# A change to a kernel

A Trainium2 kernel in raw Bass. Each change is traced through the code before it is run; then its result is given, and at the end why.

## The inputs

From the reference program:

~~~python
D_MODEL = 1024
BATCH = 1
SEQ = 256
DEPTH = 2
A_HEADS = 8
A_HEAD_DIM = 64
A_WIDTH = A_HEADS * A_HEAD_DIM
DILATED_PATTERNS = ((128, 1), (512, 4), (2048, 16))
A_HALF_STEPS = 64
A_BLOCK = 64
REL_BUCKETS = 32
REL_MAX_DISTANCE = 1024
B_HEADS = 4
B_KEY_DIM = 128
B_VAL_DIM = 256
B_K_WIDTH = B_HEADS * B_KEY_DIM
B_V_WIDTH = B_HEADS * B_VAL_DIM
B_GATE_RANK = 16
B_GATE_NORMALIZER = 16.0
C_HEADS = 12
C_HEAD_DIM = 128
C_WIDTH = C_HEADS * C_HEAD_DIM
MIX_WIDTH = A_WIDTH + B_V_WIDTH
AB_IN_WIDTH = 3 * A_WIDTH + 2 * B_K_WIDTH + B_V_WIDTH + 2 * B_GATE_RANK + MIX_WIDTH
C_IN_WIDTH = 5 * C_WIDTH
CHUNK = 32
N_EVEN = (DEPTH + 1) // 2
N_ODD = DEPTH // 2
NORM_EPS = 1e-5
DEEPNORM_ALPHA = (2 * DEPTH) ** 0.25
DEEPNORM_BETA = (8 * DEPTH) ** -0.25
DN_HEADS = 8
DN_DK = 64
DN_DV = 64
DN_CHUNK = 64
CONV_W = 4
DN_QKV = DN_HEADS * (2 * DN_DK + DN_DV)
NSA_HEADS = 8
NSA_GROUPS = 2
NSA_HPG = NSA_HEADS // NSA_GROUPS
NSA_DH = 64
CMP_LEN = 32
CMP_STRIDE = 16
SEL_LEN = 64
def setup_inputs(seed=0):
    out = dict(first_inputs(seed))
    for name, value in second_inputs(seed + 1).items():
        if name != "x":
            out[name + "_2"] = value
    return out
def setup_inputs(seed=0):
    import zlib
    import numpy as np
    out = dict(_drawn_inputs(seed))
    spreads = {}
    factors = {'gla_gate_up': 2.699,
     'gla_gate_bias': 4.956,
     'gla_norm': 7.85,
     'hgrn_lower_bounds': 8.0,
     'hgrn_norm': 8.0,
     'rel_bias': 8.0,
     'b_ada_2': 3.366,
     'norm_mix_2': 2.7,
     'dn_norm_2': 6.5,
     'cmp_pos_2': 7.676,
     'q_norm_2': 8.0,
     'k_norm_2': 8.0,
     'norm_ffn_2': 4.588}
    for name, (base, spread) in spreads.items():
        noise = np.random.default_rng([zlib.crc32(name.encode()), seed]).standard_normal(out[name].shape)
        drawn = base * np.exp(spread * noise) if base else spread * noise
        out[name] = jnp.asarray(drawn.astype(out[name].dtype))
    for name, factor in factors.items():
        out[name] = (out[name] * factor).astype(out[name].dtype)
    return out
~~~

## The kernel

This version passes the check below. Parts that the changes do not touch are left out, as marked.

~~~python
from contextlib import ExitStack
import numpy as np
import concourse.bass as bass
from concourse import mybir
F32 = mybir.dt.float32
I32 = mybir.dt.int32
U8 = mybir.dt.uint8
U32 = mybir.dt.uint32
ALU = mybir.AluOpType
ACT = mybir.ActivationFunctionType
AX = mybir.AxisListType
P = 128
S = 256
NT = S // P
D = 1024
# ... lines 16 to 18 left out
B_HEADS, B_VAL = 4, 256
C_HEADS, C_VAL = 12, 128
CHUNK = 32
NCH = S // CHUNK
# ... lines 23 to 29 left out
REL_BUCKETS = 32
# ... lines 31 to 47 left out
def t5_bucket(rel):
    half = REL_BUCKETS // 2
    exact = half // 2
    n = np.abs(rel)
    large = exact + (np.log(np.maximum(n, 1) / exact) / np.log(REL_MAX / exact) * (half - exact)).astype(np.int32)
    large = np.minimum(large, half - 1)
    return np.where(rel > 0, half, 0) + np.where(n < exact, n, large)
C_ID, C_SCAN, C_CAUSAL, C_FREQ, C_CMPM, C_CMPB, C_TRI, C_ROW4, C_EXP, C_BLK = 0, 128, 640, 896, 928, 960, 992, 1120, 1136, 1144
C_BEFORE, C_ONE, C_SLOT = C_BLK + P, C_BLK + 2 * P, C_BLK + 3 * P
C_FLOATS = C_SLOT + P
# ... lines 58 to 60 left out
def constants():
# ... lines 62 to 66 left out
    f[:, C_SCAN:C_SCAN + S] = t % CHUNK != 0
    f[:, C_SCAN + S:C_SCAN + 2 * S] = t % CHUNK != CHUNK - 1
# ... lines 69 to 80 left out
    for j in range(4):
        f[:, C_ROW4 + j] = p[:, 0] // CHUNK == j
    f[:, C_EXP:C_EXP + N_EXP] = np.arange(N_EXP)
    same = p // CHUNK == c // CHUNK
# ... lines 85 to 102 left out
def network(nc, I, const_f, const_m, const_hot, const_times, out, upto=9):
    ctx = ExitStack()
    with ctx:
# ... lines 106 to 108 left out
        def sem(name):
            if name not in sems:
                sems[name] = ctx.enter_context(nc.semaphore(name))
            return sems[name]
# ... lines 113 to 116 left out
        MODB = sb("MODB", [P, 3 * D])
        ROW = sb("ROW", [P, 2 * D])
        CF = sb("CF", [P, C_FLOATS])
# ... lines 120 to 125 left out
        PSA = ctx.enter_context(nc.psum_tensor("PSA", [P, 2, 1024], F32))
        PSB = ctx.enter_context(nc.psum_tensor("PSB", [P, 4, 512], F32))
        SCR = RING[:, MIX_SLOTS * SLOT:SLOTS * SLOT]
        SM = SCR[:, 9728:10240].rearrange("p (d t) -> p d t", d=2)
        lrT = SCR[0:16, 10240:10752].rearrange("p (d t) -> p d t", d=2)
        up_w = SCR[0:16, 10752:11776].rearrange("p (d f) -> p d f", d=2)
        squares = SCR[:, 11776:12032]
        lr_w = SCR[:, 12032:12288].rearrange("p (k n) -> p k n", k=KC)
        bias_dram = nc.dram_tensor("bias_by_distance", [A_HEADS, DIST], F32, kind="Internal")
        ident = CF[:, C_ID:C_ID + P]
        at = [0]
        def keep(n):
            at[0] += n
            assert at[0] <= 1664
            return small[:, at[0] - n:at[0]]
# ... lines 141 to 155 left out
        def columns(w, c0, n, slot=None):
# ... lines 157 to 246 left out
        def take(act, n, dst, func=ACT.Copy, scale=1.0, cols=512, tokens=True):
# ... lines 248 to 250 left out
            act.activation(dst, src, func, scale=scale).then_inc(sem("pair_taken"), 1)
# ... lines 252 to 254 left out
        def pe_turn(pe, src, n_chunks, name):
            for g in range(n_chunks // 2):
# ... lines 257 to 260 left out
                for j in range(2):
                    for t in range(NT):
                        mm = pe.transpose(PSB[:, k % 4, S * j + P * t:S * j + P * t + P],
                                          src[:, t, P * (2 * g + j):P * (2 * g + j) + P], ident)
# ... lines 265 to 277 left out
        def pe_attention(pe, base, heads, qT, kT, v, out_at, causal, fresh=True):
# ... lines 279 to 289 left out
            for h in range(heads):
                i = base + h
                if h + 1 < heads:
# ... lines 293 to 296 left out
                for t in range(NT):
                    for c in range(t + 1 if causal else NT):
                        mm = pe.transpose(PSB[:, 2 + i % 2, S * c + P * t:S * c + P * t + P],
                                          s_buf[i % 2][:, t, P * c:P * c + P], ident)
# ... lines 301 to 308 left out
        def act_attention(act, base, heads, causal, sums, fresh=True):
            for h in range(heads):
                i = base + h
                act.wait_ge(sem("att_scored"), i + 1)
                for t in range(NT):
                    w = P * (t + 1) if causal else S
                    e = act.activation(s_buf[i % 2][:, t, 0:w], s_buf[i % 2][:, t, 0:w], ACT.Exp,
                                       bias=amx[i % 8][:, t:t + 1], accum_out=sums[:, t * heads + h:t * heads + h + 1])
# ... lines 317 to 320 left out
                if causal:
                    act.activation(p_buf[i % 2][:, 0, :], PSB[:, 2 + i % 2, 0:S], ACT.Copy)
                    e = act.activation(p_buf[i % 2][:, 1, P:S], PSB[:, 2 + i % 2, S + P:2 * S], ACT.Copy)
                else:
                    e = act.activation(p_buf[i % 2], PSB[:, 2 + i % 2, :].rearrange("p (c q) -> p c q", c=NT), ACT.Copy)
                e.then_inc(sem("att_turned_taken"), 1)
        def dve_attention(dve, base, heads, causal, bias, fresh=True):
            for h in range(heads):
# ... lines 329 to 331 left out
                    dve.wait_ge(sem("att_turned"), i - 1)
                    dve.wait_ge(sem("att_turned_taken"), i - 1)
                for t in range(NT):
                    w = P * (t + 1) if causal else S
                    dve.scalar_tensor_tensor(s_buf[i % 2][:, t, 0:w], PSB[:, i % 2, S * t:S * t + w], A_DIM ** -0.5,
                                             bias(t, h, w), ALU.mult, ALU.add)
                dve.drain()
                for t in range(NT):
                    w = P * (t + 1) if causal else S
                    e = dve.tensor_reduce(amx[i % 8][:, t:t + 1], s_buf[i % 2][:, t, 0:w], AX.X, ALU.max, negate=True)
                e.then_inc(sem("att_scored"), 1)
        gla_at = [0]
        def scratch(n):
            gla_at[0] += n
            assert gla_at[0] <= (SLOTS - MIX_SLOTS) * SLOT
            return SCR[:, gla_at[0] - n:gla_at[0]]
        G_B = [scratch(S) for _ in range(2)]
        G_D = [scratch(2 * S).rearrange("p (a t) -> p a t", a=2) for _ in range(2)]
        G_E = [scratch(4 * S).rearrange("p (a t) -> p a t", a=4) for _ in range(2)]
        G_Q = [scratch(2 * S).rearrange("p (a t) -> p a t", a=2) for _ in range(2)]
        G_K = [scratch(2 * S).rearrange("p (a t) -> p a t", a=2) for _ in range(2)]
# ... lines 353 to 359 stand in the diff
        def chunked(a):
            return a.rearrange("p (c t) -> p c t", t=CHUNK)
        def dve_decay(dve, j, d, g):
            if j >= 2:
                dve.wait_ge(sem("gla_exp"), j - 1)
            m = CF[:, C_SCAN + d * S:C_SCAN + d * S + S]
            if d == 0:
                dve.tensor_tensor_scan(G_B[d], m, g, 0.0, ALU.mult, ALU.add)
            else:
                dve.tensor_tensor_scan(G_B[d][:, ::-1], m[:, ::-1], g[:, ::-1], 0.0, ALU.mult, ALU.add)
            dve.drain()
            b = chunked(G_B[d])
            for k, where in enumerate((ref_at[d], last_at[d])):
                e = dve.tensor_tensor(chunked(G_D[d][:, k, :]), b,
                                      b[:, :, where:where + 1].broadcast_to([P, NCH, CHUNK]), ALU.subtract)
            e.then_inc(sem("gla_decay"), 1)
        def act_exp(act, j, d, scale):
            act.wait_ge(sem("gla_decay"), j + 1)
            if j >= 2:
                act.wait_ge(sem("gla_scaled"), j - 1)
            act.activation(G_E[d][:, 0, :], G_D[d][:, 0, :], ACT.Exp, scale=scale)
            act.activation(G_E[d][:, 1, :], G_B[d], ACT.Exp, scale=scale)
            act.activation(G_E[d][:, 2:4, :], G_D[d], ACT.Exp, scale=-scale).then_inc(sem("gla_exp"), 1)
        def dve_scale(dve, j, d, q, k, q_scale):
            dve.wait_ge(sem("gla_exp"), j + 1)
            if j >= 2:
                dve.wait_ge(sem("gla_done"), j - 1)
            dve.scalar_tensor_tensor(G_Q[d], G_E[d][:, 0:2, :], q_scale, q.unsqueeze(1).broadcast_to([P, 2, S]),
                                     ALU.mult, ALU.mult)
            dve.tensor_copy(G_EB[d], chunked(G_E[d][:, 1, :])[:, :, last_at[d]])
            dve.tensor_tensor(G_K[d], G_E[d][:, 2:4, :], k.unsqueeze(1).broadcast_to([P, 2, S]), ALU.mult)\
                .then_inc(sem("gla_scaled"), 1)
        def dve_mask(dve, j, d):
            dve.wait_ge(sem("gla_scores"), j + 1)
# ... lines 394 to 406 stand in the diff
                else:
                    dve.drain()
# ... lines 409 to 507 stand in the diff
            counts["dve_rs"] = k
            dve.tensor_scalar(a, a, scale, eps, ALU.mult, ALU.add).then_inc(sem("rs_ready"), 1)
            dve.wait_ge(sem("rs_done"), k)
        def act_rs(act, a):
            k = counts.get("act_rs", 0) + 1
            counts["act_rs"] = k
            act.wait_ge(sem("rs_ready"), k)
            act.activation(a, a, ACT.Ln)
            act.drain()
            act.activation(a, a, ACT.Exp, scale=-0.5).then_inc(sem("rs_done"), 1)
        def pe_out(pe, its, YT):
            for n, it in enumerate(its):
                wait_item(pe, it)
                W = view(it)
                for t in range(NT):
                    for hf in range(2):
                        for c in range(4):
                            mm = pe.matmul(PSA[:, t, 512 * hf:512 * hf + 512], YT[:, 4 * n + c, P * t:P * t + P],
                                           W[:, c, 512 * hf:512 * hf + 512], start=(n == 0 and c == 0),
                                           stop=(n == len(its) - 1 and c == 3))
                mm.then_inc(sem("item_used"), 1)
# ... lines 529 to 555 left out
        def dve_head_norm(dve, y, heads, V, gain, gate_ready, gate):
            m = ms[:, 0:NT * heads]
            dve_rs(dve, m, 1.0 / V, LN_EPS)
            rs = m.rearrange("p (t h) -> p t h", t=NT)
            for t in range(NT):
                yy = y[:, t, :].rearrange("p (h v) -> p h v", h=heads)
                dve.tensor_tensor(yy, yy, rs[:, t, :].unsqueeze(2).broadcast_to([P, heads, V]), ALU.mult)
            wait_row(dve, gain)
            dve.drain()
            dve.tensor_tensor(y, y, row_at(gain).unsqueeze(1).broadcast_to([P, NT, heads * V]), ALU.mult)
# ... lines 566 to 573 left out
        gla_v = proj[:, 2048:4096].rearrange("p (t f) -> p t f", t=NT)
        gla_g = [g.rearrange("p (h t) -> p h t", h=4) for g in (proj[:, 4096:5120], MODB[:, 2048:3072])]
# ... lines 576 to 585 left out
        c_k = [MODB[:, 1024 * (1 + d):1024 * (2 + d)].rearrange("p (a t) -> p a t", a=4) for d in range(2)]
        c_g = [proj[:, 1024 * (1 + d):1024 * (2 + d)].rearrange("p (a t) -> p a t", a=4) for d in range(2)]
        c_v = proj[:, 3072:4096].rearrange("p (t f) -> p t f", t=NT)
        c_gate = proj[:, 4096:5120].rearrange("p (t f) -> p t f", t=NT)
        def pe_first(pe):
# ... lines 591 to 599 left out
            phase(pe, "attention")
            pe_attention(pe, 0, A_HEADS,
                         lambda h: ab_q[64 * (h % 2):64 * (h % 2) + 64, h // 2, :],
                         lambda h: ab_k[64 * (h % 2):64 * (h % 2) + 64, h // 2, :],
                         lambda c, h: ab_v[:, c, 64 * h:64 * h + 64],
                         lambda t, h: PSA[:, h % 2, 512 * t + 64 * (h // 2):512 * t + 64 * (h // 2) + 64], False)
            phase(pe, "attention done")
            project_features(pe, AB_GLA[0])
            project_features(pe, AB_GLA[1])
            project_tokens(pe, AB_GLA[2])
            project_tokens(pe, AB_GLA[3])
            for d in range(2):
                for c in range(KC):
                    mm = pe.matmul(PSB[0:16, d, 0:S], lr_w[:, c, 16 * d:16 * d + 16], HT[:, c, :],
                                   start=(c == 0), stop=(c == KC - 1))
            mm.then_inc(sem("lr_done"), 1)
            pe.wait_ge(sem("lr_taken"), 1)
            pe.wait_ge(sem("pair_taken"), 7)
            for d in range(2):
                for h in range(B_HEADS):
                    mm = pe.matmul(PSA[:, d, S * h:S * h + S], up_w[:, d, P * h:P * h + P], lrT[:, d, :],
# ... lines 621 to 628 stand in the diff
            phase(pe, "y")
            pe_turn(pe, Y3, MC, "y")
            pe.wait_ge(sem("turned_taken"), KC // 2 + MC // 2)
            pe_out(pe, AB_OUT, YT)
            phase(pe, "x1")
        def act_first(act):
            act.wait_ge(sem("consts"), 16 * N_CONST)
            take(act, AB_Q, ab_q, cols=S, tokens=False)
            take(act, AB_K, ab_k, cols=S, tokens=False)
            take(act, AB_V, ab_v)
            phase(act, "attention")
            act_attention(act, 0, A_HEADS, False, att_sum)
            phase(act, "attention done")
            take(act, AB_GLA[0], ab_q, cols=S, tokens=False, scale=P ** -0.5)
            take(act, AB_GLA[1], ab_k, cols=S, tokens=False)
            take(act, AB_GLA[2], gla_v[:, :, 0:512])
            take(act, AB_GLA[3], gla_v[:, :, 512:1024])
            act.wait_ge(sem("lr_done"), 1)
            act.activation(lrT[:, :, :], PSB[0:16, 0:2, 0:S], ACT.Copy).then_inc(sem("lr_taken"), 1)
            for d in range(2):
                z = z_log[d]
# ... lines 650 to 654 left out
            act_gla(act, 0, B_HEADS, B_VAL, 1.0 / GLA_NORM,
                    lambda h: Y3[:, :, 512 + B_VAL * h:512 + B_VAL * h + B_VAL])
            phase(act, "scan done")
            act_rs(act, ms[:, 0:NT * B_HEADS])
# ... lines 659 to 663 left out
        def dve_first(dve):
            dve.memset(SM[:, :, :], 0.0)
# ... lines 666 to 675 left out
            dve.drain()
            for t in range(NT):
                for par in range(2):
                    rs = att_rs[:, t * A_HEADS + par:(t + 1) * A_HEADS:2]
                    dst = Y3[:, t, 0:512].rearrange("p (h o e) -> p h o e", o=2, e=64)[:, :, par, :]
                    dve.tensor_tensor(dst, PSA[:, par, 512 * t:512 * t + 256].rearrange("p (h e) -> p h e", e=64),
                                      rs.unsqueeze(2).broadcast_to([P, 4, 64]), ALU.mult)
            phase(dve, "attention done")
            for d in range(2):
                z = z_log[d]
                zr = z_raw[d]
                dve.wait_ge(sem("gate_logits"), d + 1)
                for h in range(B_HEADS):
                    dve.tensor_scalar(zr[:, S * h:S * h + S], PSA[:, d, S * h:S * h + S],
                                      gate_bias[:, 4 * d + h:4 * d + h + 1], None, ALU.add)
                dve.drain()
                dve.scalar_tensor_tensor(z, zr, -1.0, zr, ALU.mult, ALU.min).then_inc(sem("gate_abs"), 1)
            for d in range(2):
                z = z_log[d]
                zr = z_raw[d]
                dve.wait_ge(sem("gate_log"), d + 1)
# ... lines 697 to 703 stand in the diff
                          lambda: dve.wait_ge(sem("pair_taken"), 10), ab_gate[:, :, 512:MIX])
            dve.tensor_tensor(Y3[:, :, 0:512], Y3[:, :, 0:512], ab_gate[:, :, 0:512], ALU.mult)
            phase(dve, "y")
            take_turned(dve, YT, MC)
            dve_layer_norm(dve, AB_OUT, 0)
            phase(dve, "x1")
        def pool_first(pool):
            pool.wait_ge(sem("bias_row_taken"), 1)
            pool.dma_start(bias_dram[:, :], tab_sb).then_inc(sem("bias_stored"), 16)
            pool.wait_ge(sem("bias_stored"), 16)
            src = bass.AP(tensor=bias_dram, offset=1, ap=[[1, P], [DIST, A_HEADS], [1, 3 * P]])
            pool.dma_start(bias_t, src).then_inc(sem("bias_spread"), 16)
            for n, src in enumerate(row_list):
                if n >= 2:
                    pool.wait_ge(sem("row_used"), n - 1)
                pool.dma_start(row_at(n), src.broadcast_to([P, src.shape[1]])).then_inc(sem(f"row_loaded{n % 2}"), 16)
        N_C0 = B_HEADS
        C_PAIRS = 10
        NSA_HPG = NSA_H // NSA_G
        def pe_second(pe):
            pe_turn(pe, X, KC, "x")
            pe.wait_ge(sem("turned_taken"), KC + MC // 2)
            for g in range(3):
                for n in C_GROUP[g][0:3]:
                    project_features(pe, n)
# ... lines 729 to 736 stand in the diff
            pe_out(pe, C_OUT, YT)
            phase(pe, "x2")
        def act_second(act):
            act.wait_ge(sem("lower_diff"), 1)
            act.activation(lb, lower[:, 0, :], ACT.Exp).then_inc(sem("lower_exp"), 1)
            for g in range(3):
                take(act, C_GROUP[g][0], c_q, func=ACT.Silu, cols=S, tokens=False)
                for d in range(2):
                    take(act, C_GROUP[g][1 + d], c_g[d], func=ACT.Exp, scale=-1.0, cols=S, tokens=False)
                take(act, C_GROUP[g][3], c_v)
                for d in range(2):
                    act.wait_ge(sem("forget"), 2 * g + d + 1)
                    act.activation(c_g[d], c_g[d], ACT.Ln)
                take(act, C_GROUP[g][4], c_gate, func=ACT.Silu)
                phase(act, "scan")
                act_gla(act, N_C0 + 4 * g, 4, C_VAL, 1.0,
                        lambda h: Y3[:, :, 512 * g + P * h:512 * g + P * h + P])
                act_rs(act, ms[:, 0:NT * 4])
                phase(act, "scan done")
            act_rs(act, stat[:, 4:6])
            phase(act, "x2")
        def dve_second(dve):
            take_turned(dve, HT, KC)
            dve.tensor_tensor(lower[:, 0, :], lower[:, 0, :], lower[:, 1, :], ALU.subtract)\
                .then_inc(sem("lower_diff"), 1)
            dve.wait_ge(sem("lower_exp"), 1)
            dve.tensor_scalar(lb, lb, 1.0, None, ALU.add)
            dve.drain()
            dve.reciprocal(lb, lb)
            dve.drain()
            dve.tensor_scalar(omlb, lb, -1.0, 1.0, ALU.mult, ALU.add)
            dve.drain()
            for g in range(3):
                for d in range(2):
                    dve.wait_ge(sem("pair_taken"), C_PAIRS + 5 * g + 2 + d)
                    f = c_g[d]
                    dve.tensor_scalar(f, f, 1.0, None, ALU.add)
                    dve.drain()
                    dve.reciprocal(f, f)
                    dve.drain()
                    dve.tensor_tensor(f, f, omlb[:, 4 * g:4 * g + 4].unsqueeze(2).broadcast_to([P, 4, S]), ALU.mult)
                    dve.drain()
                    dve.tensor_tensor(f, f, lb[:, 4 * g:4 * g + 4].unsqueeze(2).broadcast_to([P, 4, S]), ALU.add)
                    dve.drain()
                    dve.tensor_scalar(c_k[d], f, -1.0, 1.0, ALU.mult, ALU.add).then_inc(sem("forget"), 1)
# ... lines 782 to 790 stand in the diff
            dve_layer_norm(dve, C_OUT, 1)
            phase(dve, "x2")
        asked = {}
        def need(eng, name):
            k = asked.get((eng, name), 0) + 1
            asked[eng, name] = k
            eng.wait_ge(sem(name), k)
        cT = keep(8)
        pos_i = keep(4)
        pos_f = keep(4)
        trig = [keep(96).rearrange("p (g f) -> p g f", g=3) for _ in range(2)]
        conv_w = keep(96).rearrange("p (l c w) -> p l c w", l=DEPTH, w=CONV_W)
        dn_prm = keep(32).rearrange("p (l k h) -> p l k h", l=DEPTH, k=2)
        ab_raw = keep(32).rearrange("p (t k h) -> p t k h", t=NT, k=2)
        beta = keep(16).rearrange("p (t h) -> p t h", t=NT)
        decay_g = keep(16).rearrange("p (t h) -> p t h", t=NT)
        dn_ss = keep(32)
        dn_rs = dn_ss.rearrange("p (t h) -> p t h", t=NT)
        gcol = keep(8)
        grest = keep(8)
        e_gc = keep(8)
# ... lines 812 to 848 left out
        def half(a, n):
# ... lines 850 to 910 left out
        def act_ada(act, its):
            need(act, "x_ready")
            for t in range(NT):
                e = act.activation(H2[:, t, :], X[:, t, :], ACT.Square, accum_out=rms_x[:, t:t + 1])
            act.drain().then_inc(sem("x_squared"), 1)
            act_rs(act, rms_x)
            for m in range(3):
                k = pair_of("act")
                act.wait_ge(sem("item_used"), its[2 * m + 1] + 1)
                act.activation(MODB[:, D * m:D * m + D], PSA[:, k % 2, :], ACT.Copy).then_inc(sem("pair_taken"), 1)
        def dve_ada(dve, rws):
# ... lines 922 to 927 left out
            m0, m1, m2 = [MODB[:, D * m:D * m + D] for m in range(3)]
# ... lines 929 to 946 left out
        def dve_positions(dve):
# ... lines 948 to 950 left out
            for g in range(3):
                dve.tensor_scalar(ang[:, g, :], CF[:, C_FREQ:C_FREQ + HALF], pos_f[:, g:g + 1], None, ALU.mult)
# ... lines 953 to 978 left out
        def pe_delta(pe, l):
# ... lines 980 to 990 left out
            for t in range(NT):
                for g in range(3):
# ... lines 993 to 995 left out
                    for j in range(4):
                        mm = pe.transpose(PSB[:, k % 4, P * j:P * j + P], CONV[:, 4 * g + j, P * t:P * t + P], ident)
                    mm.then_inc(sem("turned"), 1)
            phase(pe, "tokens")
            for t in range(NT):
                need(pe, "g_spread")
                for h in range(DN_H):
                    pe.matmul(PSA[:, 0, P * h:P * h + P], MT[:, h, :], CF[:, C_TRI:C_TRI + P], start=True, stop=True)
                pe.matmul(PSB[:, 0, 0:DN_H], CF[:, C_TRI:C_TRI + P], decay_g[:, t, :], start=True, stop=True)
                pe.matmul(PSB[:, 0, DN_H:2 * DN_H], CF[:, C_BLK:C_BLK + P], decay_g[:, t, :], start=True, stop=True)\
                    .then_inc(sem("gc_sums"), 1)
                need(pe, "dn_rows")
                for k, src in enumerate((DK, DBK, DQ, DQD)):
                    for m in range(4):
                        mm = pe.transpose(PSB[:, k, P * m:P * m + P], src[:, 2 * m:2 * m + 2, :].rearrange("p a e -> p (a e)"), ident)
# ... lines 1011 to 1017 left out
                for heads in HALVES:
                    need(pe, "inv_first")
                    for h in heads:
                        mm = pe.transpose(PSA[:, 0, P * h:P * h + P], TT[:, h, :], ident)
                    mm.then_inc(sem("inv_turned"), 1)
                for n in range(1, len(LEVELS)):
                    for heads in HALVES:
                        need(pe, "inv_ready")
                        for h in heads:
                            mm = pe.matmul(PSA[:, 0, P * h:P * h + P], MT[:, h, :], TI[:, h, :], start=True, stop=True)
                        mm.then_inc(sem("inv_z"), 1)
                    for heads in HALVES:
                        need(pe, "inv_z_taken")
                        if n + 1 < len(LEVELS):
                            for h in heads:
                                pe.matmul(PSA[:, 1, P * h:P * h + P], TT[:, h, :], ZZ[:, h, :], start=True, stop=True)
                        for h in heads:
# ... lines 1035 to 1039 left out
                for h in range(DN_H):
                    o, m = h % 2, h // 2
                    mm = pe.matmul(PSA[64 * o:64 * o + 64, 0, P * m:P * m + P], DKBE[:, h, :], TT[:, h, :],
                                   start=(m == 0), stop=True, skip_group_check=True)
                mm.then_inc(sem("w_ready"), 1)
                for h in range(DN_H):
                    o, m = h % 2, h // 2
                    mm = pe.matmul(PSB[:, o, 64 * m:64 * m + 64], TT[:, h, :], DVB[:, h, :], start=(m == 0), stop=False,
                                   skip_group_check=True)
                need(pe, "w_taken")
                for c in range(2):
                    r = DN_C * c
                    need(pe, "dn_state")
                    for h in range(DN_H):
                        o, m = h % 2, h // 2
                        mm = pe.matmul(PSB[r:r + 64, o, 64 * m:64 * m + 64], WT[64 * o:64 * o + 64, m, r:r + 64],
                                       state_sb[64 * o:64 * o + 64, m, :], start=False, stop=True, skip_group_check=True)
                    mm.then_inc(sem("v_new"), 1)
                    for h in range(DN_H):
                        o, m = h % 2, h // 2
                        pe.matmul(PSB[r:r + 64, 2 + o, 64 * m:64 * m + 64], QDT[64 * o:64 * o + 64, m, r:r + 64],
                                  state_sb[64 * o:64 * o + 64, m, :], start=(m == 0), stop=False, skip_group_check=True)
                    need(pe, "v_new_taken")
                    for h in range(DN_H):
                        o, m = h % 2, h // 2
                        mm = pe.matmul(PSA[64 * o:64 * o + 64, 1, 64 * m:64 * m + 64], DKD[r:r + 64, h, :],
                                       VNEW[r:r + 64, h, :], start=(m == 0), stop=True, skip_group_check=True)
                    mm.then_inc(sem("dn_update"), 1)
                for h in range(DN_H):
                    o, m = h % 2, h // 2
                    mm = pe.matmul(PSB[:, 2 + o, 64 * m:64 * m + 64], AT[:, h, :], VNEW[:, h, :], start=False, stop=True,
                                   skip_group_check=True)
# ... lines 1072 to 1075 left out
        def act_delta(act, l):
# ... lines 1077 to 1091 left out
            for t in range(NT):
# ... lines 1093 to 1100 left out
                act.activation(KT, PSB[:, 0, :].rearrange("p (m t) -> p m t", m=4), ACT.Copy)
                act.activation(BQT[:, :, 0, :], PSB[:, 1, :].rearrange("p (m t) -> p m t", m=4), ACT.Copy)
                act.activation(BQT[:, :, 1, :], PSB[:, 2, :].rearrange("p (m t) -> p m t", m=4), ACT.Copy)
                act.activation(QDT, PSB[:, 3, :].rearrange("p (m t) -> p m t", m=4), ACT.Copy)
                act.drain().then_inc(sem("dn_turned_taken"), 1)
                for _ in LEVELS[1:]:
                    for a in range(len(HALVES)):
                        need(act, "inv_z")
                        act.activation(half(ZZ, a), PSA[:, 0, 512 * a:512 * a + 512], ACT.Copy)\
                            .then_inc(sem("inv_z_taken"), 1)
                need(act, "w_ready")
                act.activation(WT, PSA[:, 0, 0:512].rearrange("p (m t) -> p m t", m=4), ACT.Copy).then_inc(sem("w_taken"), 1)
# ... lines 1113 to 1115 left out
        def dve_delta(dve, l):
# ... lines 1117 to 1159 left out
            for t in range(NT):
# ... lines 1161 to 1194 left out
                def level(n, heads):
                    mask = CM[:, M_LEVEL + n * P:M_LEVEL + n * P + P].unsqueeze(1)
                    return mask.broadcast_to([P, len(heads), P])
                for heads in HALVES:
                    hs = slice(heads[0], heads[-1] + 1)
                    dve.tensor_tensor(TT[:, hs, :], LT[:, hs, :], level(0, heads), ALU.mult)
                    dve.tensor_tensor(MT[:, hs, :], LT[:, hs, :], level(1, heads), ALU.mult)
                    dve.drain()
                    dve.scalar_tensor_tensor(TT[:, hs, :], TT[:, hs, :], -1.0,
                                             ident.unsqueeze(1).broadcast_to([P, len(heads), P]), ALU.mult, ALU.add)\
                        .then_inc(sem("inv_first"), 1)
                for a in range(len(HALVES)):
                    need(dve, "inv_turned")
                    dve.tensor_copy(half(TI, a), PSA[:, 0, 512 * a:512 * a + 512]).then_inc(sem("inv_ready"), 1)
                for n in range(1, len(LEVELS)):
                    for a, heads in enumerate(HALVES):
                        hs = slice(heads[0], heads[-1] + 1)
                        need(dve, "inv_tz")
                        if n + 1 < len(LEVELS):
                            dve.tensor_tensor(half(TI, a), half(TI, a), PSA[:, 1, 512 * a:512 * a + 512], ALU.subtract)
                            dve.tensor_tensor(MT[:, hs, :], LT[:, hs, :], level(n + 1, heads), ALU.mult)
                        dve.tensor_tensor(half(TT, a), half(TT, a), PSB[:, a, :], ALU.subtract)
# ... lines 1217 to 1250 left out
        def pe_nsa(pe, l):
# ... lines 1252 to 1257 left out
            for kind in range(2):
                for g in range(NSA_G):
                    for t in range(NT):
                        mm = pe.transpose(PSB[0:NSA_D, kind, S * g + P * t:S * g + P * t + P],
                                          KV1[:, t, 64 * (2 * kind + g):64 * (2 * kind + g) + 64], ident)
# ... lines 1263 to 1280 left out
            for g in range(NSA_G):
                for i in range(4):
                    mm = pe.matmul(PSB[32 * i:32 * i + N_CMP, 1, 64 * g:64 * g + 64], hid[:, 32 + 15 * g:47 + 15 * g], w2[:, 1, :],
                                   start=(g == 0), stop=True, skip_group_check=True)
# ... lines 1285 to 1292 left out
            pe.transpose(PSB[:, 0, 0:30], KC_DUP.rearrange("p k e -> p (k e)"), ident[0:30, 0:30]).then_inc(sem("kc_turned"), 1)
# ... lines 1294 to 1303 left out
            for t in range(NT):
                for g in range(NSA_G):
                    mm = pe.transpose(PSB[:, 2, S * t + P * g:S * t + P * g + P],
                                      PC[:, t, 4 * g:4 * g + 4, :].rearrange("p h c -> p (h c)"), ident)
# ... lines 1308 to 1326 left out
        def act_nsa(act, l):
# ... lines 1328 to 1334 left out
            act.activation(XT.rearrange("p k g t -> p (k g t)"), PSB[0:64, 0:2, :].rearrange("p a b -> p (a b)"), ACT.Copy)\
                .then_inc(sem("cmp_turned_taken"), 1)
            act.wait_ge(sem("item_used"), L["cmp"] + 1)
            act.activation(cmp_pb[0:64, :], PSB[0:64, 2, 64:66], ACT.Copy)
# ... lines 1339 to 1350 left out
            act.activation(KCT, PSB[:, 0, 0:30], ACT.Copy).then_inc(sem("kc_taken"), 1)
# ... lines 1352 to 1355 left out
            act.activation(PCT.rearrange("p t g q -> p (t g q)"), PSB[:, 2, :], ACT.Copy).then_inc(sem("cmp_ptaken"), 1)
# ... lines 1357 to 1360 left out
        def dve_nsa(dve, l):
# ... lines 1362 to 1421 left out
            for o in range(2):
                for t in range(NT):
                    dve.scalar_tensor_tensor(SCB.rearrange("p t (m o) c -> p t m o c", o=2)[:, t, :, o, 0:15],
                                             PSB[:, o, 64 * t:64 * t + 64].rearrange("p (m c) -> p m c", m=4)[:, :, 0:15], NSA_D ** -0.5,
                                             CF[:, C_CMPB + 16 * t:C_CMPB + 16 * t + 15].unsqueeze(1).broadcast_to([P, 4, 15]),
# ... lines 1427 to 1433 left out
            for t in range(NT):
                dve.tensor_tensor(PC[:, t, :, 0:15], SCB[:, t, :, 0:15],
                                  CF[:, C_CMPM + 16 * t:C_CMPM + 16 * t + 15].unsqueeze(1).broadcast_to([P, NSA_H, 15]), ALU.mult)
# ... lines 1437 to 1451 left out
            for kind in range(2):
                dve_attention(dve, att_base(l, kind), NSA_H, True,
                              lambda t, h, w: CF[:, C_CAUSAL + P * (1 - t):C_CAUSAL + P * (1 - t) + w], kind == 0)
# ... lines 1455 to 1480 left out
        def dve_join(dve, l):
# ... lines 1482 to 1495 left out
            dve.tensor_tensor(YM2, ps, MODB[:, 2 * D:3 * D].unsqueeze(1).broadcast_to([P, NT, D]), ALU.mult)
# ... lines 1497 to 1500 left out
        def pe_router(pe):
# ... lines 1502 to 1507 left out
            pe.matmul(PSB[:, 1, 0:8], CF[:, C_BEFORE:C_BEFORE + P], chosen[:, 0, :], start=True, stop=True)
            pe.matmul(PSB[:, 1, 8:16], CF[:, C_BEFORE:C_BEFORE + P], chosen[:, 1, :], start=True, stop=False)
            pe.matmul(PSB[:, 1, 8:16], CF[:, C_ONE:C_ONE + P], chosen[:, 0, :], start=False, stop=True)
            for t in range(NT):
                mm = pe.matmul(PSB[:, 1, 16:24], CF[:, C_ONE:C_ONE + P], chosen[:, t, :], start=(t == 0), stop=(t == NT - 1))
# ... lines 1513 to 1518 left out
        def dve_router(dve):
# ... lines 1520 to 1530 left out
            place = CF[:, C_EXP:C_EXP + N_EXP]
# ... lines 1532 to 1578 left out
        def dve_select(dve, dst, turn, weighted):
            for t in range(NT):
                col = bass.ds(turn, 1)
                if weighted:
                    dve.tensor_scalar(dst[:, t, :], CF[:, C_SLOT:C_SLOT + P], t_place[:, t, col], t_weight[:, t, col],
                                      ALU.is_equal, ALU.mult)
                else:
                    dve.tensor_scalar(dst[:, t, :], CF[:, C_SLOT:C_SLOT + P], t_place[:, t, col], None, ALU.is_equal)
# ... lines 1587 to 1600 left out
        def pe_expert(pe, l, e, turn):
# ... lines 1602 to 1624 left out
            for k in range(CHUNKS):
# ... lines 1626 to 1643 left out
                if moe and k == 11:
                    pe.wait_ge(sem("added"), 2 * turn + 2)
                    pe.wait_ge(sem("select_w"), turn + 1)
                    for t in range(NT):
                        mm = pe.transpose(PSA[:, 1, P * t:P * t + P], SELW[:, t, :], ident)
# ... lines 1649 to 1654 left out
        def act_expert(act, l, e, turn):
            moe = l == 1
            width = P if moe else S
            for k in range(CHUNKS):
# ... lines 1659 to 1662 left out
                if moe and k == 12:
                    act.wait_ge(sem("select_turned"), turn + 1)
                    act.activation(SELT.rearrange("p t q -> p (t q)"), PSA[:, 1, 0:S], ACT.Copy).then_inc(sem("select_t"), 1)
            if moe:
# ... lines 1667 to 1670 left out
                act.activation(YG, PSA[:, 0, :], ACT.Copy).then_inc(sem("rows_kept"), 1)
        def act_tokens(act):
            act.activation(HTG.rearrange("p k s -> p (k s)"), PSA[:, 1, :], ACT.Copy).then_inc(sem("tokens_taken"), 1)
# ... lines 1674 to 1696 left out
        def dve_ffn_end(dve):
            for t in range(NT):
                dve.tensor_tensor(ACC[:, t, :], ACC[:, t, :], MODB[:, 2 * D:3 * D], ALU.mult)
# ... lines 1700 to 1771 left out
        consts = [(CF[:, :], const_f), (PROJ[:, 0:M_BYTES], const_m), (hot_sb, const_hot), (times_sb, const_times),
# ... lines 1773 to 1858 left out
def kernel(**inputs):
# ... lines 1860 to 1863 left out
    arrays.update(zip(("const_f", "const_m", "const_hot", "const_times"), constants()))
# ... lines 1865 to 1870 left out
~~~

## The check

Each version is built for the chip and then run in the instruction-level simulator with its race detector on. The run must end, and the outputs must be finite and agree with the reference within bounds. A version can fail by a data race, a semaphore race, a deadlock, NaN or inf, wrong values, a read of memory that it has not written, or a refusal by the build. The simulator fills memory that was never written with NaN and refuses most reads of bytes that still belong to an earlier tile. The race detector takes semaphore waits and drains, with what follows from them, as order. Queue order serves between TensorE's matmuls and transposes, except in the row-tile case below; on another engine it does not order a compute instruction's write after an earlier compute instruction's read, whatever the distance. It also counts as data races, when nothing orders them, two engines on one PSUM bank and 32-partition quadrant, reads included; two matmuls from different row tiles of one tiling mode into one bank and quadrant; and two Pool instructions in which different Q7 cores both read or both write the same 16 partitions, the cores being counted from each operand's start partition. A wait on an engine's compute instruction covers its earlier compute instructions. Most reads of SBUF or PSUM bytes last written under another tensor's name are refused, padding included.

## Change 1, to the kernel above

~~~diff
--- before.py
+++ after.py
@@ -353,7 +353,6 @@
         G_KT = [scratch(S).rearrange("p (t f) -> p t f", t=NT) for _ in range(2)]
         G_ST = [scratch(7 * 256) for _ in range(2)]
         G_EB = [keep(NCH) for _ in range(2)]
-        VM = MODB[:, 0:2048]
         ms = keep(NT * 12)
         ref_at = (CHUNK // 2 - 1, CHUNK // 2)
         last_at = (CHUNK - 1, 0)
@@ -394,13 +393,10 @@
             dve.copy_predicated(SM[:, d, :], CM[:, M_GLA + d * S:M_GLA + d * S + S], PSB[:, 3, 0:S])\
                 .then_inc(sem("gla_masked"), 1)
         def dve_states(dve, j, d, V):
-            per = 1024 // V
+            dve.wait_ge(sem("gla_updates"), j + 1)
             for s in range(NCH - 1):
                 c = s if d == 0 else NCH - 1 - s
-                u = (NCH // per) * j + s // per
-                if s % per == 0:
-                    dve.wait_ge(sem("gla_updates"), u + 1 + (2 * B_HEADS if per == NCH else 0))
-                U = PSA[:, (u if per < NCH else d) % 2, V * (c % per):V * (c % per) + V]
+                U = updates(j, s, V)
                 new = G_ST[d][:, V * s:V * s + V]
                 if s == 0:
                     e = dve.tensor_copy(new, U)
@@ -409,99 +405,96 @@
                     e = dve.scalar_tensor_tensor(new, G_ST[d][:, V * (s - 1):V * s], G_EB[d][:, c:c + 1], U,
                                                  ALU.mult, ALU.add)
                 e.then_inc(sem("gla_state"), 1)
-        def pe_gla(pe, n, V, v):
-            per = 1024 // V
-            O = PSB[:, n % 2, 0:2 * V].rearrange("p (t v) -> p t v", t=NT)
-            for d in range(2):
-                j = 2 * n + d
-                pe.wait_ge(sem("gla_scaled"), j + 1)
-                for t in range(NT):
-                    pe.transpose(PSB[:, 2, P * t:P * t + P], G_K[d][:, 1, P * t:P * t + P], ident)
-                for t in range(NT):
-                    mm = pe.matmul(PSB[:, 3, P * t:P * t + P], G_K[d][:, 0, P * t:P * t + P],
-                                   G_Q[d][:, 0, P * t:P * t + P], start=True, stop=True)
-                mm.then_inc(sem("gla_scores"), 1)
+        def pe_gla(pe, n0, heads, V, v):
+            gla_scores(pe, 2 * n0)
+            for j in range(2 * n0, 2 * (n0 + heads)):
+                n, d = j // 2, j % 2
+                O = PSB[:, n % 2, 0:2 * V].rearrange("p (t v) -> p t v", t=NT)
+                values = [v(t, n - n0) for t in range(NT)]
                 pe.wait_ge(sem("gla_masked"), j + 1)
                 if d == 0 and n >= 2:
                     pe.wait_ge(sem("gla_out_taken"), n - 1)
                 for t in range(NT):
-                    pe.matmul(O[:, t, :], SM[:, d, P * t:P * t + P], v(t), start=(d == 0 and t == 0), stop=False,
+                    pe.matmul(O[:, t, :], SM[:, d, P * t:P * t + P], values[t], start=(d == 0 and t == 0), stop=False,
                               skip_group_check=True)
                 pe.wait_ge(sem("gla_turned_taken"), j + 1)
-                pe.wait_ge(sem("gla_spread"), n + 1)
-                for half in range(NCH // per):
-                    u = (NCH // per) * j + half
-                    if per == NCH:
-                        if j >= 2:
-                            pe.wait_ge(sem("gla_state"), 7 * (j - 1))
-                        for t in range(NT):
-                            mm = pe.matmul(PSA[:, d, 512 * t:512 * t + 512], G_KT[d][:, t, :],
-                                           VM[:, 512 * t:512 * t + 512], start=True, stop=True)
-                    else:
-                        t = half if d == 0 else 1 - half
-                        if u >= 2:
-                            pe.wait_ge(sem("gla_state"), 7 * (j - 1) + (4 if half == 0 else 7))
-                        for k in range(2):
-                            mm = pe.matmul(PSA[:, u % 2, 512 * k:512 * k + 512], G_KT[d][:, t, :],
-                                           VM[:, 1024 * t + 512 * k:1024 * t + 512 * k + 512], start=True, stop=True)
-                    mm.then_inc(sem("gla_updates"), 1)
-                    if per < NCH:
-                        inter(pe, n, d, V, O, range(half * 3, half * 3 + 3) if half == 0 else range(3, 7), d == 1 and half == 1)
-                if per == NCH:
-                    inter(pe, n, d, V, O, range(0, 7), d == 1)
-        def inter(pe, n, d, V, O, steps, last):
-            j = 2 * n + d
-            for s in steps:
-                c = s + 1 if d == 0 else NCH - 2 - s
-                pe.wait_ge(sem("gla_state"), 7 * j + s + 1)
-                r = CHUNK * (c % 4)
-                mm = pe.matmul(O[r:r + CHUNK, c // 4, :], G_Q[d][:, 1, CHUNK * c:CHUNK * c + CHUNK],
-                               G_ST[d][:, V * s:V * s + V], start=False, stop=True, skip_group_check=True)
-            if steps[-1] == 6:
+                if j >= 2:
+                    pe.wait_ge(sem("gla_state"), 7 * (j if V > P else j - 1))
+                for s in range(NCH):
+                    c = s if d == 0 else NCH - 1 - s
+                    r = CHUNK * (c % 4)
+                    if s < NCH - 1:
+                        mm = pe.matmul(updates(j, s, V), G_KT[d][r:r + CHUNK, c // 4, :], values[c // 4][r:r + CHUNK, :],
+                                       start=True, stop=True)
+                mm.then_inc(sem("gla_updates"), 1)
+                if j + 1 < 2 * (n0 + heads):
+                    gla_scores(pe, j + 1)
+                for s in range(NCH - 1):
+                    c = s + 1 if d == 0 else NCH - 2 - s
+                    pe.wait_ge(sem("gla_state"), 7 * j + s + 1)
+                    r = CHUNK * (c % 4)
+                    mm = pe.matmul(O[r:r + CHUNK, c // 4, :], G_Q[d][:, 1, CHUNK * c:CHUNK * c + CHUNK],
+                                   G_ST[d][:, V * s:V * s + V], start=False, stop=True, skip_group_check=True)
                 mm.then_inc(sem("gla_done"), 1)
+        def updates(j, s, V):
+            if V > P:
+                return PSA[:, s // 4, V * (s % 4):V * (s % 4) + V]
+            return PSA[:, j % 2, V * s:V * s + V]
+        def gla_scores(pe, j):
+            d = j % 2
+            pe.wait_ge(sem("gla_scaled"), j + 1)
+            if j >= 1:
+                pe.wait_ge(sem("gla_turned_taken"), j)
+                pe.wait_ge(sem("gla_masked"), j)
+            for t in range(NT):
+                pe.transpose(PSB[:, 2, P * t:P * t + P], G_K[d][:, 1, P * t:P * t + P], ident)
+            for t in range(NT):
+                mm = pe.matmul(PSB[:, 3, P * t:P * t + P], G_K[d][:, 0, P * t:P * t + P],
+                               G_Q[d][:, 0, P * t:P * t + P], start=True, stop=True)
+            mm.then_inc(sem("gla_scores"), 1)
         def act_gla(act, n0, heads, V, scale, y):
-            total = 2 * (n0 + heads)
+            end = 2 * (n0 + heads)
+            def square(n):
+                act.wait_ge(sem("gla_out_taken"), n + 1)
+                for t in range(NT):
+                    act.activation(squares[:, 0:V], y(n - n0)[:, t, :], ACT.Square,
+                                   accum_out=ms[:, t * heads + n - n0:t * heads + n - n0 + 1])
+                    act.drain()
             act_exp(act, 2 * n0, 0, scale)
             act_exp(act, 2 * n0 + 1, 1, scale)
-            for n in range(n0, n0 + heads):
-                for d in range(2):
-                    j = 2 * n + d
-                    act.wait_ge(sem("gla_scores"), j + 1)
-                    act.activation(G_KT[d], PSB[:, 2, 0:S].rearrange("p (t f) -> p t f", t=NT), ACT.Copy)\
-                        .then_inc(sem("gla_turned_taken"), 1)
-                    if j + 2 < total:
-                        act_exp(act, j + 2, d, scale)
-                act.wait_ge(sem("gla_out_taken"), n + 1)
-                for t in range(NT):
-                    e = act.activation(squares[:, 0:V], y(n - n0)[:, t, :], ACT.Square,
-                                       accum_out=ms[:, t * heads + n - n0:t * heads + n - n0 + 1])
-                    act.drain()
-                act.drain().then_inc(sem("gla_squared"), 1)
-        def dve_gla(dve, n0, heads, V, q, k, g, v, y, q_scale):
+            for j in range(2 * n0, end):
+                act.wait_ge(sem("gla_scores"), j + 1)
+                act.activation(G_KT[j % 2], PSB[:, 2, 0:S].rearrange("p (t f) -> p t f", t=NT), ACT.Copy)\
+                    .then_inc(sem("gla_turned_taken"), 1)
+                if j + 2 < end:
+                    act_exp(act, j + 2, j % 2, scale)
+                if j % 2 == 0 and j > 2 * n0:
+                    square(j // 2 - 1)
+            square(n0 + heads - 1)
+            act.drain().then_inc(sem("gla_squared"), 1)
+        def dve_gla(dve, n0, heads, V, q, k, g, y, q_scale):
             total = heads * 2
             def decay(i):
                 dve_decay(dve, 2 * n0 + i, i % 2, g(i % 2, i // 2))
+            def scaled(i):
+                dve_scale(dve, 2 * n0 + i, i % 2, q(i // 2), k(i % 2, i // 2), q_scale)
+            def take_out(h):
+                dve.wait_ge(sem("gla_done"), 2 * (n0 + h) + 2)
+                dve.tensor_copy(y(h), PSB[:, (n0 + h) % 2, 0:2 * V].rearrange("p (t v) -> p t v", t=NT))\
+                    .then_inc(sem("gla_out_taken"), 1)
             decay(0)
             decay(1)
-            for h in range(heads):
-                n = n0 + h
-                if h >= 1:
-                    dve.wait_ge(sem("gla_done"), 2 * n)
-                vm = VM[:, 0:NCH * V].rearrange("p (t c v) -> p t c v", t=NT, c=4)
-                for t in range(NT):
-                    for c in range(4):
-                        e = dve.tensor_scalar(vm[:, t, c, :], v(t, h), CF[:, C_ROW4 + c:C_ROW4 + c + 1], None, ALU.mult)
-                e.then_inc(sem("gla_spread"), 1)
-                for d in range(2):
-                    j = 2 * n + d
-                    dve_scale(dve, j, d, q(h), k(d, h), q_scale)
-                    dve_mask(dve, j, d)
-                    if 2 * h + d + 2 < total:
-                        decay(2 * h + d + 2)
-                    dve_states(dve, j, d, V)
-                dve.wait_ge(sem("gla_done"), 2 * n + 2)
-                dve.tensor_copy(y(h), PSB[:, n % 2, 0:2 * V].rearrange("p (t v) -> p t v", t=NT))\
-                    .then_inc(sem("gla_out_taken"), 1)
+            scaled(0)
+            for i in range(total):
+                dve_mask(dve, 2 * n0 + i, i % 2)
+                if i + 1 < total:
+                    scaled(i + 1)
+                if i + 2 < total:
+                    decay(i + 2)
+                if i % 2 == 0 and i > 0:
+                    take_out(i // 2 - 1)
+                dve_states(dve, 2 * n0 + i, i % 2, V)
+            take_out(heads - 1)
         counts = {}
         def dve_rs(dve, a, scale, eps):
             k = counts.get("dve_rs", 0) + 1
@@ -621,8 +614,7 @@
                                    start=True, stop=True)
                 mm.then_inc(sem("gate_logits"), 1)
             phase(pe, "scan")
-            for n in range(B_HEADS):
-                pe_gla(pe, n, B_VAL, lambda t, n=n: gla_v[:, t, B_VAL * n:B_VAL * n + B_VAL])
+            pe_gla(pe, 0, B_HEADS, B_VAL, lambda t, h: gla_v[:, t, B_VAL * h:B_VAL * h + B_VAL])
             phase(pe, "scan done")
             for n in AB_GATE:
                 project_tokens(pe, n)
@@ -697,7 +689,7 @@
                 dve.scalar_tensor_tensor(gla_g[d].rearrange("p h t -> p (h t)"), zr, 0.0, z, ALU.min, ALU.subtract)
             phase(dve, "scan")
             dve_gla(dve, 0, B_HEADS, B_VAL, lambda h: ab_q[:, h, :], lambda d, h: ab_k[:, h, :],
-                    lambda d, h: gla_g[d][:, h, :], lambda t, h: gla_v[:, t, B_VAL * h:B_VAL * h + B_VAL],
+                    lambda d, h: gla_g[d][:, h, :],
                     lambda h: Y3[:, :, 512 + B_VAL * h:512 + B_VAL * h + B_VAL], 1.0)
             phase(dve, "scan done")
             dve_head_norm(dve, Y3[:, :, 512:MIX], B_HEADS, B_VAL, R_GLA,
@@ -729,8 +721,7 @@
                 for n in C_GROUP[g][3:5]:
                     project_tokens(pe, n)
                 phase(pe, "scan")
-                for h in range(4):
-                    pe_gla(pe, N_C0 + 4 * g + h, C_VAL, lambda t, h=h: c_v[:, t, P * h:P * h + P])
+                pe_gla(pe, N_C0 + 4 * g, 4, C_VAL, lambda t, h: c_v[:, t, P * h:P * h + P])
                 phase(pe, "scan done")
             pe_turn(pe, Y3, MC, "y")
             pe.wait_ge(sem("turned_taken"), KC + MC)
@@ -782,9 +773,8 @@
                 phase(dve, "scan")
                 y = Y3[:, :, 512 * g:512 * g + 512]
                 dve_gla(dve, N_C0 + 4 * g, 4, C_VAL, lambda h: c_q[:, h, :], lambda d, h: c_k[d][:, h, :],
-                        lambda d, h: c_g[d][:, h, :], lambda t, h: c_v[:, t, P * h:P * h + P],
-                        lambda h: y[:, :, P * h:P * h + P], P ** -0.5)
-                dve.wait_ge(sem("gla_squared"), N_C0 + 4 * g + 4)
+                        lambda d, h: c_g[d][:, h, :], lambda h: y[:, :, P * h:P * h + P], P ** -0.5)
+                dve.wait_ge(sem("gla_squared"), g + 2)
                 dve_head_norm(dve, y, 4, C_VAL, R_HGRN[g], lambda: None, c_gate)
                 phase(dve, "scan done")
             take_turned(dve, YT, MC)
~~~

### Trace

1. The hunks in order.
- Hunk 1 removes `VM`, a view of `MODB[:, 0:2048]`.
- Hunk 2, `dve_states`: one wait `gla_updates >= j + 1` for each j, and `U = updates(j, s, V)` in PSA.
- Hunk 3, `pe_gla`: one loop over j, scores issued one j ahead by `gla_scores` (PSB banks 2 and 3), and update matmuls that now read 32-partition slices `G_KT[d][r:r + CHUNK, ...]` and `values[...][r:r + CHUNK, :]` into PSA. `act_gla`: `square` is delayed, and `gla_squared` is incremented once per call. `dve_gla`: the spread is gone, `scaled(i + 1)` precedes `dve_states(i)`, and `take_out` is delayed.
- Hunks 4 to 7: call sites change, and the wait becomes `gla_squared >= g + 2`.

2. Removed `VM`. Its writer (`vm` by `tensor_scalar`), its readers on TensorE and both sides of `gla_spread` go together in the printed lines. Nothing printed still waits on `gla_spread`. The new source is `gla_v` or `c_v`, written by `take` on ScalarE before `phase(act, "scan")` or its counterpart. The body of `phase` is left out, but the old code read the same buffers on the vector side after the same phase. No unwritten read is visible.

3. Update addresses. `PSA` is [P, 2, 1024] fp32, so each middle index is 4 KiB, or two banks of 512 floats. For V = 256, `PSA[:, s // 4, V * (s % 4):...]` gives these places:
- s=0: index 0, columns 0:256, first bank
- s=1: index 0, columns 256:512, first bank
- s=2 and s=3: second bank
- s=4 and s=5: third bank
- s=6: fourth bank

No output crosses a bank, and the columns are disjoint. For V = 128, `PSA[:, j % 2, 128 * s]` puts s=0..3 in one bank and s=4..6 in the next.

4. Array rows of those matmuls. With d=0, c=s and `r = CHUNK * (c % 4)`: s=0 has r=0, s=1 has r=32, s=2 has r=64, s=3 has r=96, s=4 has r=0, s=5 has r=32 and s=6 has r=64. The contraction is 32 rows starting at r, so the operands' start partition selects a different row tile each time. The start values 0, 32, 64 and 96 are legal. The stationary operand has 128 columns, so every output covers partitions 0 to 127, all four quadrants.

5. Question: can s=0 and s=1 run together on one bank? For j=0, s=0 writes the first bank of PSA from row tile 0, and s=1 writes the same bank, all quadrants, from row tile 32. The loop holds only `mm = pe.matmul(updates(j, s, V), ...)`; the wait `gla_state` stands before it and `mm.then_inc(sem("gla_updates"), 1)` after it. No wait or drain lies between s=0 and s=1. The Trainium skill's PSUM page says different row tiles may not access one bank at the same time, that software must keep them apart, and that two such writes raise a collision or give wrong sums. Disjoint columns do not help, since the hazard is per bank and quadrant. TensorE queue order is not enough, because the check excepts row tiles.

6. Test against the other trips. For j=1, d=1: c=7 for s=0 (r=96) and c=6 for s=1 (r=64), again in one bank. For V=128, s=0..3 put four row tiles into one bank. The pair conflicts in every j. The conflict does not depend on data or on another engine's timing, since the matmuls are neighbours in the queue.

7. Do the printed row-tiled matmuls elsewhere meet the same rule? In `pe_delta`, `WT[64 * o:64 * o + 64, ...]` goes to `PSB[r:r + 64, o, ...]`, so each row tile has its own bank. `DKD[r:r + 64, ...]` keeps one r within a pass, and passes are separated by `need(pe, "dn_state")` and `need(pe, "v_new_taken")`. Those lines give every row tile a bank or a wait; the new loop gives neither. The removed code contracted over all 128 partitions with `G_KT[d][:, t, :]`, so it had a single row tile.

8. PSA reuse. For V=256, updates of j overwrite those of j-1; `pe.wait_ge(sem("gla_state"), 7 * j)` covers j >= 2. For j=1 that wait is skipped, but the step loop of j=0 already waited for `7 * 0 + 6 + 1` = 7. For V=128 the buffer alternates by j % 2, and `7 * (j - 1)` covers j-2. This closes.

9. Scores ahead. `gla_scores(pe, j + 1)` overwrites PSB banks 2 and 3. It waits `gla_turned_taken >= j + 1` and `gla_masked >= j + 1`, so ScalarE and VectorE have read pair j. `G_KT[j % 2]` is rewritten after `gla_scores >= j + 1`, whose matmul follows the updates of j-1 and so those of j-2. This closes.

10. Deadlock. First trips on VectorE: decay 0, decay 1, scaled 0, mask 0, scaled 1, decay 2, states 0. `scaled(1)` needs `gla_exp >= 2`, given by ScalarE's two initial calls. At j=2 `dve_scale` waits `gla_done >= 1`; TensorE reaches that after seven states of j=0, which are earlier in VectorE's order. `take_out(0)` at i=2 needs `gla_done >= 2`, fed by states 1 already issued. ScalarE's `square(0)` at j=2 follows `act_exp` of 4, whose `gla_decay >= 5` comes from `decay(4)`, before `take_out(0)`. After the last trip, `take_out(heads - 1)` waits for the final `gla_done`, then `square` follows. No cycle appears.

11. Reused SBUF on VectorE. `G_EB[d]` is rewritten by `scaled(i + 1)` while `dve_states(i - 1)` had read it. The wait `gla_done >= j` in that scale follows TensorE's waits on all seven states of j-1, so a semaphore orders it. `G_ST[d]` rewritten at j follows `gla_done >= j - 1`, so the readers of j-2 have finished. PSB output bank n % 2 is guarded by `gla_out_taken >= n - 1`.

12. `gla_squared`. One increment in `act_first`, then one for each g, so `g + 2` is 2, 3 and 4. The counts agree. The drain before the increment covers the accumulators.

13. Forecast. The ordering of scores, states, outputs and squares closes. The certain fault is the pair s=0, s=1 of the first j: two row tiles write one PSUM bank across all quadrants with nothing between them. The race detector should report it at the first update loop, before any wrong value can reach an output.

Verdict before the run: it fails with a data race (chance of passing: 4 in 100).

### Result

The version failed with a data race.

~~~text
PsumBankConflict: PSUM bank conflict (core 0): PE WRITE(PSA) and the earlier PE WRITE(PSA) both use PSUM bank 0, partitions 0-31, and nothing orders them: the earlier instruction is PE instruction #304 and engine PE is only synchronized with PE instructions through #301. PSUM collision: two Tensor Engine matmuls from different row tiles (stationary operands at SBUF partitions 0 and 32, tiling mode 32x128) write the same PSUM bank quadrant (partitions 0-127 and 0-127) without ordering. The PE array runs different row tiles of one tiling mode concurrently; on trn2 this is NRT error 1004 (PSUM_COLLISION) at 4 or more fp32 columns per matmul and silently wrong sums at 1-2 columns.
Prior Instruction I-5231 :  PE Matmult wait:S[gla_turned_taken]>=1 out=[dt.float32@PSA_set:[[2048, 128], [1, 256]]] in=[dt.float32@PROJ_set+2048:[[5120, 32], [1, 256]], dt.float32@RING_set+22016:[[28672, 32], [1, 128]]] start_tensor_calc=True stop_tensor_calc=True tile_size=(32, 128) tile_position=(0, 0) 
Current Instruction I-5232 :  PE Matmult out=[dt.float32@PSA_set+256:[[2048, 128], [1, 256]]] in=[dt.float32@PROJ_set+165888:[[5120, 32], [1, 256]], dt.float32@RING_set+939520:[[28672, 32], [1, 128]]] start_tensor_calc=True stop_tensor_calc=True tile_size=(32, 128) tile_position=(32, 0) 
~~~

## Trying a fix

Step 5 found it: I-5231 and I-5232 are the updates s=0 and s=1 of j=0, row tiles 0 and 32, PSA offsets 0 and 256, both bank 0. The repair gives each row tile c % 4 its own PSA bank in `updates`, for both V.

~~~diff
--- before.py
+++ after.py
@@ -438,7 +438,7 @@
                 mm.then_inc(sem("gla_done"), 1)
         def updates(j, s, V):
-            if V > P:
-                return PSA[:, s // 4, V * (s % 4):V * (s % 4) + V]
-            return PSA[:, j % 2, V * s:V * s + V]
+            c = s if j % 2 == 0 else NCH - 1 - s
+            col = 512 * (c % 2) + V * (c // 4)
+            return PSA[:, c % 4 // 2, col:col + V]
         def gla_scores(pe, j):
             d = j % 2
~~~

Chunks c and c + 4 share a row tile and a bank; their columns fit, 2 * 256 = 512, and the vector side reads through the same function. For V = 128 the pairs now share all four banks, but the step loop of j waits for `gla_state` 7 * j + 7 before the next updates, so no read overlaps a write. Left-out `phase` code must order earlier PSA users, and the first error may have hidden another fault. Chance of passing: 86 in 100.

The patched version passed the check.

The pass confirms the bank split for both V and both directions, and the check finds no second fault behind the first; it was not run on a chip. It cures the fault and keeps the narrow updates. V = 128 gives up its alternation by j % 2, so for j >= 2 the kept wait `7 * (j if V > P else j - 1)` no longer covers that case by itself; the step loop's waits do. The word on `phase` before the run rested on left-out lines.

## Why change 1 failed

The deciding rule is in the message and on the Trainium skill's PSUM page: different row tiles of one tiling mode may not write one bank and quadrant at the same time, and software must order them. TensorE queue order does not do so. Before the change `G_KT[d][:, t, :]` was contracted over all 128 partitions, so one row tile served every update. A chip is harmed too: at 256 columns the page gives error 1004 (not run).

The trace in hindsight. Steps 5 and 6 decided it, and both hold. Recounted: the bank split of s, r for both directions, `7 * 0 + 6 + 1` = 7, and `gla_squared` 2, 3, 4. The patched version keeps the reordered scores, the delayed `take_out` and the `gla_squared` counts of steps 9 to 12, so the doubts closed there are settled in the simulator. The V = 128 part of step 8 describes an alternation that the patched version no longer has. Step 2 rested partly on the left-out body of `phase`.

To carry over. When a full-height TensorE contraction is split into slices of 32 or 64 partitions, list the row tile, PSUM bank and output quadrants of every matmul that no wait or drain separates from the others; different row tiles of one tiling mode need different banks or quadrants, or a semaphore wait or drain between them, even at disjoint columns.
